# A change to a kernel

A Trainium2 kernel in raw Bass. Each change is traced through the code before it is run; then its result is given, and at the end why.

## The inputs

From the reference program:

~~~python
D_MODEL = 1024
BATCH = 1
SEQ = 256
DEPTH = 1
N_META = 16
NORM_EPS = 1e-6
HG_HEADS = 8
HG_DK = D_MODEL // HG_HEADS
HG_DV = D_MODEL // HG_HEADS
HG_WIDTH = HG_HEADS * HG_DK
HG_CHUNK = 16
MLA_HEADS = 8
QK_NOPE = 128
QK_ROPE = 64
V_HEAD = 128
Q_LORA = 256
KV_LORA = 256
ROPE_THETA = 10000.0
ATTN_BLOCK = 128
FFN_HIDDEN = ((8 * D_MODEL + 3 * 256 - 1) // (3 * 256)) * 256
IN_SIZES = (HG_WIDTH, HG_WIDTH, HG_WIDTH, HG_WIDTH,
            Q_LORA, KV_LORA, QK_ROPE,
            D_MODEL, D_MODEL)
IN_COLS = sum(IN_SIZES)
DEPTH_2 = 2
D_MIX = D_MODEL
D_CONV = D_MIX // 2
CONV_WIDTH = 31
N_HEADS = 8
HEAD_DIM = 64
D_ATTN = N_HEADS * HEAD_DIM
N_IDX_HEADS = 8
IDX_DIM = 64
TOPK_MAX = 256
Q_BLOCK = 64
POS_BLOCK = 128
LN_EPS = 1e-5
IDX_SCALE = IDX_DIM ** -0.5
IDX_W_SCALE = N_IDX_HEADS ** -0.5
DEEPNORM_ALPHA = (2.0 * DEPTH_2) ** 0.25
DEEPNORM_BETA = (8.0 * DEPTH_2) ** -0.25
D_IN = sum(IN_SIZES_2)
_drawn_inputs = setup_inputs
def setup_inputs(seed=0):
    out = dict(first_inputs(seed))
    for name, value in second_inputs(seed + 1).items():
        if name != "x":
            out[name + "_2"] = value
    return out
def setup_inputs(seed=0):
    import zlib
    import numpy as np
    out = dict(_drawn_inputs(seed))
    spreads = {}
    factors = {'b_gate': 6.228,
     'lb_logits': 2.87,
     'q_a_norm_g': 4.014,
     'kv_a_norm_g': 3.595,
     'ffn_post_g': 2.691,
     'conv_b_2': 8.0,
     'conv_ln_g_2': 8.0,
     'conv_ln_b_2': 8.0,
     'post_ln_g_2': 3.706,
     'post_ln_b_2': 4.009}
    for name, (base, spread) in spreads.items():
        noise = np.random.default_rng([zlib.crc32(name.encode()), seed]).standard_normal(out[name].shape)
        drawn = base * np.exp(spread * noise) if base else spread * noise
        out[name] = __import__('jax').numpy.asarray(drawn.astype(out[name].dtype))
    for name, factor in factors.items():
        out[name] = (out[name] * factor).astype(out[name].dtype)
    return out
~~~

## The kernel

This version passes the check below. Parts that the changes do not touch are left out, as marked.

~~~python
from contextlib import ExitStack
import numpy as np
import concourse.bass as bass
from concourse import mybir
F32 = mybir.dt.float32
F32R = mybir.dt.float32r
U32 = mybir.dt.uint32
ALU = mybir.AluOpType
ACT = mybir.ActivationFunctionType
P = 128
META = 16
SEQ = 256
L = META + SEQ
D = 1024
DC = D // P
# ... lines 16 to 28 left out
DEPTH2 = 2
# ... lines 30 to 38 left out
ALPHA = (2.0 * DEPTH2) ** 0.25
COL2 = dict(a=0, g=512, zc=1024, q=1536, k=2048, v=2560, za=3072, qi=3584, ki=4096)
KEY_CHUNKS = [(0, 128), (128, 128), (256, 16)]
# ... lines 42 to 49 left out
def shape_constants():
    c = np.zeros((P, N_CONST), np.float32)
    def put(name, a):
        at, n = CONST[name]
        c[:a.shape[0], at:at + n] = a
# ... lines 55 to 97 left out
for _l in range(DEPTH2):
    for _n, _k in (("g", 1), ("a", 1), ("g", 2), ("a", 2)):
        STREAM += [(f"L{_l}{_n}{_k - 1}", 1)]
    STREAM += [(f"L{_l}kw", 4)]
    for _n, _k in (("qi", 2), ("q", 2), ("k", 2), ("v", 2), ("zc", 2), ("za", 2), ("wo", 4)):
        STREAM += items(f"L{_l}{_n}", _k)
def pieces(item):
# ... lines 105 to 108 left out
    if item[2:] == "kw":
# ... lines 110 to 113 left out
def by_halves(item):
    return item[:1] == "L" and item[2:] != "kw" and item[2:-1] in ("q", "k", "qi")
# ... lines 116 to 133 left out
def part(name, c):
    return f"{name}{c // 2}", c % 2
# ... lines 136 to 152 left out
    at = 0
# ... lines 154 to 157 left out
TURN_AT = {3: 0, 4: 1, 5: 2}
ORDER = [(n, i) for n, k in (("c0", 2), ("c1", 2), ("kpe", 1)) for i in range(k)]
# ... lines 160 to 179 left out
for _l in range(DEPTH2):
    ORDER += [part(f"L{_l}{n}", 2 * j + i) for j in range(2) for n in ("g", "a") for i in range(2)]
    ORDER += [(f"L{_l}kw", 0), part(f"L{_l}qi", 0), (f"L{_l}kw", 1)]
    ORDER += [part(f"L{_l}{n}", i) for n, i in [("qi", 1), ("qi", 2), ("qi", 3)] + IDX_FIRST + IDX_FILL]
    for _i, (_n, _m) in enumerate(ROPE_FILL):
        ORDER += [part(f"L{_l}{_n}", _m)] + ([(f"L{_l}vt", TURN_AT[_i])] if _i in TURN_AT else [])
    ORDER += [part(f"L{_l}{n}", i) for s in range(DSA_N[_l] + DSA_LAG + 1) for n, i, _, end in z_chunks(_l, s) if end == DC]
    ORDER += [part(f"L{_l}wo", c) for c in range(DC)]
CHUNK = {c: i for i, c in enumerate(ORDER)}
# ... lines 189 to 195 left out
    PREV[_it] = _last[_s]
    _last[_s] = _it
ENDS = {g: SPLIT[x] for x, g in CHUNK.items() if x in SPLIT}
BANK = [_g % 2 for _g in range(len(ORDER))]
for _h in range(HEADS):
    BANK[CHUNK["vT", _h]], BANK[CHUNK["kT", _h]] = 2 + _h % 4, 2 + _h % 2
    BANK[CHUNK["S", _h]], BANK[CHUNK["o", _h]] = 4 + _h % 2, 6 + _h % 2
PS_AT = [0] * len(ORDER)
FFI_BANKS = (0, 1, 3, 4, 5, 6)
for _c in range(DC):
    BANK[CHUNK[part("hgo", _c)]] = (6, 7, 0, 1)[_c % 4]
    BANK[CHUNK[part("mix", _c)]] = 4 + _c % 4
    PS_AT[CHUNK[part("mix", _c)]] = _c // 4 * SEQ
    BANK[CHUNK["ffo", _c]] = 4 + _c % 4
    PS_AT[CHUNK["ffo", _c]] = _c // 4 * SEQ
for _i in range(4):
# ... lines 212 to 217 stand in the diff
OUT, _outs = [], dict(chunk_out=0, gated=0, h_mid=0, h_ready=0, state=0, lo_by_dve=4)
GATED = ["L0a0", "L0a1", "L1a0", "L1a1"] + [f"ffi{2 * _j + 1}" for _j in range(FFN_ITEMS)]
for _n, _m in ORDER:
    _by = "gated" if _n in GATED else "h_mid" if _n.startswith("mix") else "h_ready" if _n == "ffo" \
        else "state" if _n == "S" else "lo_by_dve" if _n.startswith("hgo") else "chunk_out"
    if _n[2:-1] == "wo":
        OUT.append(("pln_z", pln(int(_n[1]), f"z{2 * int(_n[-1]) + _m}")))
        continue
    _outs[_by] += 1
    OUT.append((_by, _outs[_by]))
MLA_USED = dict(wqb0=("wqb", 9), wqb1=("wqb", 11), wkvb0=("wkvb", 10), wkvb1=("wkvb", 13))
def bass_blocks(nc, a, out):
    ctx = ExitStack()
    with ctx:
        def sb(name, shape, dt=F32):
            return ctx.enter_context(nc.sbuf_tensor(name, shape, dt))
        sems = {}
        def sem(name):
            if name not in sems:
                sems[name] = ctx.enter_context(nc.semaphore(name))
            return sems[name]
# ... lines 239 to 255 left out
        def in_zone(name, at, *shape):
            return nc.alloc_sbuf_tensor_at(name, [P, *shape], F32R, offset=zone_at + 4 * at)
        sq = sb("sq", [P, 2, L])
        nrm = sb("nrm", [P, 2, L])
        class Zone:
            def __init__(self, t, at=0):
                self.t, self.at = t, at
            def __call__(self, *shape):
                n = int(np.prod(shape))
                v = self.t[:, self.at:self.at + n]
                self.at += n
                if len(shape) == 2:
                    v = v.rearrange("p (a b) -> p a b", b=shape[1])
                if len(shape) == 3:
                    v = v.rearrange("p (a b c) -> p a b c", b=shape[1], c=shape[2])
                return v
        PS = ctx.enter_context(nc.psum_tensor("PS", [P, 8, 512], F32))
# ... lines 273 to 324 left out
        gained_at = z.at
        q2, k2 = z(4, L), z(4, L)
        assert z.at <= 10752, z.at
        with_gain = dict(post=Zone(zoneB)(DC, SEQ), fpost=Zone(zoneA, gained_at)(DC, SEQ))
        token_sums, token_inv, inv_wide = PS[:, 2:4, SEQ], small[:, 62:64], PS[:, 2, 0:SEQ]
        z = Zone(zoneB)
        q2r = z(4, L)
        v2 = z(3, HEADS * HD)
        szc, sza = z(CC, L), z(CC, L)
        o_tok = Zone(zoneB, z.at)(2, HEADS * HD)
        relu = z(2, L)
        score = z(2, L)
        rope2_a = z(2, L)
        sel = z(2, L)
        top8 = z(2, 8)
        at2_s, at2_p, at2_pt = z(2, L), z(DSA_LAG + 1, 3 * P), z(2, 3 * P)
        at2_min, at2_sum = z(DSA_N[0]), z(DSA_N[0])
# ... lines 342 to 348 stand in the diff
        vT2 = keep[:, 0:4 * L].rearrange("p (c t) -> p c t", c=4)
        assert z.at <= 13440, z.at
        out_tok = zoneA[:, 0:2 * D].rearrange("p (t d) -> p t d", t=2)
        x_tok = zoneB[:, 8992:8992 + 2 * D].rearrange("p (t d) -> p t d", t=2)
        m_tok = zoneB[:, 8992 + 2 * D:8992 + 4 * D].rearrange("p (t d) -> p t d", t=2)
        x_nrm = zoneB[:, 4224:4224 + 3 * D].rearrange("p (t d) -> p t d", t=3)
        x_sums, x_rs = small[:, 48:51], small[:, 52:55]
        last_mean, last_sq, last_inv = small[:, 56:58], small[:, 58:60], small[:, 60:62]
        g_rows, b_rows = u_t[:, :, :].rearrange("p a b -> p (a b)")[:, 0:D], keep[:, 0:D]
        BY_POOL = [(0, 0, 0, 512), (1, 1, 0, 256), (1, 1, 256, 256)]
        STORES = [(0, 0, 0, 512, "lo_L1y", DC + 1), (1, 0, 0, 512, "out_ready", 1), (0, 1, 0, 256, "out_ready", 2),
                  (1, 1, 0, 256, "lo_L1y", DC + 2), (0, 1, 256, 256, "out_ready", 3), (1, 1, 256, 256, "lo_L1y", DC + 3)]
        sums_7 = PS[:, BANK[CHUNK[part(f"L{DEPTH2 - 1}wo", DC - 2)]], SEQ:SEQ + 4]
        sums_1, seven = (PS[:, 3, 2 * P:2 * P + 2], PS[:, 2, 0:2]), meta_rows[:, 0:4]
        def block_at(t, half):
            return PS[:, 4 + 2 * t + half, :]
        def slot(name):
# ... lines 366 to 380 left out
        def out_of_psum(eng, name, m=0):
            by, count = OUT[CHUNK[name, m]]
            eng.wait_ge(sem(by), count)
# ... lines 384 to 397 left out
        def _(sp):
# ... lines 399 to 401 left out
            def free(name):
                before = PREV[name]
                if before in MLA_USED:
                    sp.wait_ge(sem("chunk_done"), CHUNK[MLA_USED[before]] + 1)
# ... lines 406 to 411 left out
            def load(name, w, n):
                k = w.shape[1]
# ... lines 414 to 448 left out
            for l in range(DEPTH2):
# ... lines 450 to 453 left out
                free(f"L{l}kw")
                dst = slot(f"L{l}kw")[:, 0:DC * P].rearrange("p (k n) -> p k n", k=DC)
                for at, c0 in ((0, 0), (32, 40), (64, 32), (96, 32)):
                    full(f"L{l}kw", sp.dma_start(dst[:, :, at:at + 32], w2[:, :, COL2["ki"] + c0:COL2["ki"] + c0 + 32]))
                for n in ("qi", "q", "k", "v", "zc", "za"):
# ... lines 459 to 461 left out
            sp.wait_ge(sem("chunk_done"), CHUNK[f"L{DEPTH2 - 1}vt", 2] + 1)
            for dst, name in ((g_rows, "post_ln_g_2"), (b_rows, "post_ln_b_2")):
                row = a[name][DEPTH2 - 1]
                sp.dma_start(dst, bass.AP(tensor=row.tensor, offset=row.offset, ap=[[0, P], [1, D]]))\
                    .then_inc(sem("rows_in"), 16)
            for t, half, c0, n, ready, count in STORES:
                sp.wait_ge(sem(ready), count)
# ... lines 469 to 472 left out
        def _(pe):
# ... lines 474 to 478 left out
            def done(ins):
                ins.then_inc(sem("chunk_done"), 1)
            def linear(g, lhs, rhs, n, k=DC, rows=P, ready=None):
                bank_free(g)
                for i in range(k):
                    if ready:
                        ready(i)
# ... lines 486 to 493 left out
            def chunk(name, m, x, t0=0, ready=None, free=None, first=0, end=DC):
                g = CHUNK[name, m]
                split_ready(SPLIT[name, m])
                if free:
                    pe.wait_ge(*free)
                else:
                    bank_free(g)
                _, hi_w, lo_w = piece_views(SPLIT[name, m])
                hi_x, lo_x = x
                n = hi_x.shape[2] - t0
                rows = hi_w.shape[2]
                for i in range(first, end):
                    if ready:
                        ready(i)
                    last = three(PS[0:rows, BANK[g], PS_AT[g]:PS_AT[g] + n], hi_w[:, i, :], lo_w[:, i, :],
                                 hi_x[:, i, t0:], lo_x[:, i, t0:], i == 0, i == DC - 1)
                if end == DC:
                    done(last)
            def chunks_together(names, x, t0, high, ready, tail=2):
                hi_x, lo_x = x
                n = hi_x.shape[2] - t0
# ... lines 515 to 521 left out
                def step(side, i):
                    out_, hi_w, lo_w = side
                    return three(out_, hi_w[:, i, :], lo_w[:, i, :], hi_x[:, i, t0:], lo_x[:, i, t0:],
                                 i == 0, i == DC - 1)
                for i in range(DC - tail):
                    high(i)
                    for out_, hi_w, lo_w in sides:
                        mm(out_, hi_w[:, i, :], hi_x[:, i, t0:], start=(i == 0), stop=False)
                        mm(out_, lo_w[:, i, :], hi_x[:, i, t0:], start=False, stop=False)
                    ready(i)
                    for out_, hi_w, lo_w in sides:
                        mm(out_, hi_w[:, i, :], lo_x[:, i, t0:], start=False, stop=False)
                for side in sides:
                    for i in range(DC - tail, DC):
                        ready(i)
# ... lines 537 to 551 left out
            def linear_norm(tag, chunks):
                for chunk in chunks:
                    chunk()
# ... lines 555 to 567 left out
            X = (x_hi, x_lo)
# ... lines 569 to 610 left out
            for c in range(2, 4):
                chunk(*part("c", c), X)
            chunk("kpe", 0, X)
            for c in range(HEADS):
                chunk(*part("hg", c), X, META)
# ... lines 616 to 625 left out
            for h in range(HEADS):
                if h % 4 == 0:
                    w_ready(pe, f"wqb{h // 4}")
                linear(CHUNK["wqb", h], lambda i: wq[h // 4][:, i, h % 4, 0:NOPE], lambda i: c_nrm[:, i, META:L], SEQ,
                       k=2, ready=lambda i: pe.wait_ge(sem("c_nrm"), i + 1))
# ... lines 631 to 639 left out
            def rope(tag, i, src, bank):
                if i >= 2:
                    pe.wait_ge(sem(f"{tag}_roped"), i - 1)
                rows, n = src.shape
# ... lines 644 to 646 left out
            for h in range(HEADS):
                if h % 4 == 0:
                    w_ready(pe, f"wkvb{h // 4}")
                linear(CHUNK["wkvb", h], lambda i: wkv[h // 4][:, i, h % 4, 0:NOPE], lambda i: c_nrm[:, 2 + i, :], L,
                       k=2, ready=lambda i: pe.wait_ge(sem("c_nrm"), 2 + i + 1))
                if h >= 3:
                    out_of_psum(pe, "wqb", 11)
                    rope("mla", h - 3, qpe[:, h - 3, :] if h < 7 else kpe[:, :], 6)
            pe.wait_ge(sem("c_nrm"), 8)
            for half in range(2):
                split_ready(SPLIT[f"wkvb{half}", 0])
                _, hi_w, lo_w = piece_views(SPLIT[f"wkvb{half}", 0])
                for x, (t0, n) in enumerate(KEY_CHUNKS):
                    g = CHUNK["wkvb", HEADS + 3 * half + x]
                    bank_free(g)
                    for i in range(2):
                        last = three(PS[0:n, BANK[g], 0:4 * VDIM], c_hi[:, i, t0:t0 + n], c_lo[:, i, t0:t0 + n],
# ... lines 664 to 699 left out
            out_of_psum(pe, "wkvb", HEADS - 1)
            for s in range(MLA_N + 2):
                if s == 1:
                    pe.wait_ge(sem("mla_pads"), 2)
                    out_of_psum(pe, "wkvb", 13)
                attention_step(s, "mla", MLA_STEPS, mla_scores, mla_out, att_p, att_pt, "probs", 1, (6, 7))
                if s < MLA_N:
                    chunk(*part("hg", HEADS + s), X)
                else:
                    chunk(*part("gate", s - MLA_N), X, META)
            for h in range(HEADS):
                for c in TURN_FILL.get(h, ()):
                    chunk(*part("gate", c), X, META)
# ... lines 713 to 718 left out
            for c in TURN_FILL[HEADS]:
                chunk(*part("gate", c), X, META)
            out_of_psum(pe, "vT", HEADS - 1)
            for lv in range(LEVELS + 1):
                for half in range(2):
# ... lines 724 to 733 left out
                    chunk(*LEVEL_FILL[2 * lv + half], X, META)
            pe.wait_ge(sem("level_ready"), 2 * LEVELS + 4)
            for h in range(HEADS):
# ... lines 737 to 740 left out
                if h % 2:
                    chunk(*part("hg", 28 + h // 2), X, META)
                    for i in (h - 1, h):
                        g = CHUNK["S", i]
                        bank_free(g)
                        out_of_psum(pe, "kT", i)
# ... lines 747 to 755 left out
            for h in range(HEADS):
# ... lines 757 to 764 left out
                if h == 3:
                    head_sums(0)
                    head_sums(1)
                    chunks_together([part("mlo", 0), part("mlo", 1)], X, META, high_ready("mla"), x_ready("mla"))
                if h in (5, 7):
                    chunk(*part("mlo", h // 2), X, META)
                    head_sums(h // 2)
            for c in range(4, DC):
                chunk(*part("mlo", c), X, META)
            chunks_together([part("hgo", c) for c in range(2)], (y_hi, y_lo), 0, high_ready("hg"),
                            lambda i: pe.wait_ge(sem("lo_hg" if i < 4 else "lo_by_dve"), i % 4 + 1))
            for c in range(2, DC):
                chunk(*part("hgo", c), (y_hi, y_lo))
            linear_norm("post", [lambda: chunks_together([part("mix", c) for c in range(2)], X, META, high_ready("mix"),
                                                          lambda i: pe.wait_ge(sem("lo_by_dve"), 4 + i + 1))]
                        + [lambda c=c: chunk(*part("mix", c), X, META, free=(sem("sq_post"), c - 3) if c >= 4 else None)
# ... lines 781 to 794 left out
            chunks_together([part("ffi", c) for c in range(3)], X, META, high_ready("fpre"),
# ... lines 796 to 800 left out
            for c in range(3, 4 * FFN_ITEMS):
                chunk(*part("ffi", c), X, META)
            def ffo_chunk(c):
# ... lines 804 to 808 left out
                for q in range(4):
# ... lines 810 to 812 left out
                    for i in range(hi_w.shape[1]):
# ... lines 814 to 816 left out
                        last = three(PS[:, BANK[g], PS_AT[g]:PS_AT[g] + SEQ], hi_w[:, i, :], lo_w[:, i, :], hid_hi[:, k, :], hid_lo[:, k, :],
                                     k == 0, k == FC - 1)
                    if q < 3:
                        last.then_inc(sem("piece_done"), 1)
                done(last)
            linear_norm("fpost", [lambda c=c: ffo_chunk(c) for c in range(DC)])
            for l in range(DEPTH2):
                T = f"L{l}"
                q_from = 0 if l == 0 else META
                n_q = L - q_from
                bank_free(CHUNK[part(f"{T}g", 1)])
                if l == 0:
                    turns_over(1, BANK[CHUNK[part(f"{T}g", 1)]])
                    inverse_turned(2)
                turns_over(10 if l else 3, BANK[CHUNK[part(f"{T}g", 1)]])
                chunks_together([part(f"{T}g", 0), part(f"{T}g", 1), part(f"{T}a", 0)], X, 0, high_ready(f"{T}h"),
                                x_ready("L0h") if l == 0 else
# ... lines 834 to 843 stand in the diff
                        for t in range(2):
# ... lines 845 to 850 stand in the diff
                pe.wait_ge(sem("ki_twin"), 32 * (l + 1))
                pe.wait_ge(sem("pads"), l + 1)
                for s in range(16):
                    t, h = divmod(s, HEADS)
                    q0, nq, nk = Q_TILES[t]
                    if s >= 2:
                        pe.wait_ge(sem("relu"), 16 * l + s - 1)
                    if s % HEADS == 2:
                        pe.wait_ge(sem("score"), 16 * l + s - 1)
                    mm(PS[:, 2 + s % 2, 0:nk], qir[:, h // 2, q0:q0 + nq], kir[:, h % 2, 0:nk], start=True, stop=True)\
                        .then_inc(sem("idx"), 1)
                    if s % 2:
                        n, m = IDX_FILL[s // 2]
                        chunk(*part(f"{T}{n}", m), X, q_from if n == "q" else 0)
                for i, (n, m) in enumerate(ROPE_FILL):
                    chunk(*part(f"{T}{n}", m), X, 0 if n == "v" else q_from)
                    if i in TURN_AT:
                        t0, n = KEY_CHUNKS[TURN_AT[i]]
                        g = CHUNK[f"{T}vt", TURN_AT[i]]
                        bank_free(g)
                        out_of_psum(pe, *part(f"{T}v", 3))
                        for c in range(4):
                            last = nc.tensor.transpose(PS[0:n, BANK[g], c * P:(c + 1) * P], vT2[:, c, t0:t0 + n], ident)
                        done(last)
                def dsa_attention(i):
                    A = f"{T}att"
                    if i < DSA_N[l]:
# ... lines 878 to 883 left out
                        if i < DSA_TILES:
                            last = mm(b, q2r[:, h // 2, q0:q0 + P], k2r[:, h, 0:nk], start=True, stop=True)
# ... lines 886 to 916 left out
                pe.wait_ge(sem("q_roped"), 8 * l + 7)
                out_of_psum(pe, f"{T}vt", 2)
                bank_free(CHUNK[part(f"{T}za", 2)])
                pe.wait_ge(sem("acc_out"), 2 * l + 1)
                for s in range(DSA_N[l] + DSA_LAG + 1):
                    dsa_attention(s)
                    if s == CLN_STEP[l] + 2:
                        pe.wait_ge(sem("cln_added"), 4 * l + 2)
                        mm(PS[:, 7, 0:n_q], mean_of(CONV_C), nrm[:, 1, 0:n_q], start=True, stop=True)\
                            .then_inc(sem("cln_mean"), 1)
                    if s == CLN_STEP[l] + 6:
                        pe.wait_ge(sem("cln_added"), 4 * l + 4)
                        mm(PS[:, 7, 0:n_q], mean_of(CONV_C), cln_sq[:, 0, 0:n_q], start=True, stop=True)\
# ... lines 930 to 932 left out
                    for n, m, first, end in z_chunks(l, s):
                        chunk(*part(f"{T}{n}", m), X, q_from, first=first, end=end)
# ... lines 935 to 947 left out
                chunks_together([part(f"{T}wo", c) for c in range(2)], X, q_from,
# ... lines 949 to 952 left out
                if l == DEPTH2 - 1:
                    break
                for c in range(2, DC):
                    chunk(*part(f"{T}wo", c), X, q_from)
# ... lines 957 to 970 left out
            def sums_of_seven(end):
                pe.wait_ge(sem("pln_z"), pln(DEPTH2 - 1, "pq"[end] + f"{DC - 2}"))
# ... lines 973 to 987 left out
            for c in range(2, DC - 1):
                chunk(*part(f"{T}wo", c), X, META)
                turn_out(c - 2)
            turn_out(DC - 3)
            chunk(*part(f"{T}wo", DC - 1), X, META, ready=beside_last)
            pe.wait_ge(sem("pln_z"), pln(DEPTH2 - 1, "z7"))
            sums_of_last(zT, 0)
            pe.wait_ge(sem("pln_sq"), DC * DEPTH2)
# ... lines 996 to 998 left out
        def _(pool):
# ... lines 1000 to 1014 left out
            def first_taps(l, c):
# ... lines 1016 to 1019 left out
                out_of_psum(pool, f"L{l}a{c // 2}", c % 2)
# ... lines 1021 to 1051 left out
            pool.wait_ge(sem("chunk_done"), CHUNK["start", DC + 1] + 1)
# ... lines 1053 to 1080 left out
            for l in range(DEPTH2):
# ... lines 1082 to 1110 left out
                for c in range(DC):
# ... lines 1112 to 1115 left out
                    sub(x_lo[:, c, q_from:L], ycat[:, c, q_from:L], x_hi[:, c, q_from:L], ALU.subtract)\
                        .then_inc(sem(f"lo_{T}y"), 1)
                lo_piece(SPLIT[f"{T}wo1", 1])
                lo_items(f"{T}wo2", f"L{l + 1}g0" if l + 1 < DEPTH2 else f"{T}wo3")
                if l + 1 < DEPTH2:
# ... lines 1121 to 1127 left out
        def _(act):
            af = nc.scalar.activation
            def take(name, m, dst, f=ACT.Copy, rows=P, c0=0, n=L, view=None, count=True, ahead=True, first=0, **kw):
                g = CHUNK[name, m]
                act.wait_ge(sem("chunk_done"), g + 1)
                src = PS[first:rows, BANK[g], PS_AT[g] + c0:PS_AT[g] + c0 + n]
                ins = af(dst, view(src) if view else src, f, **kw)
                if count:
                    ins.then_inc(sem("chunk_out"), 1)
                    if g in ENDS and ahead:
                        round_piece(ENDS[g] + PAIRS)
            def round_after(name, m):
                g = CHUNK[name, m]
                act.wait_ge(sem("chunk_done"), g + 1)
                round_piece(ENDS[g] + PAIRS)
            def round_piece(i):
                if i < len(PIECES):
                    w_ready(act, PIECES[i][0])
                    for src, hi_w, _ in half_views(i):
                        ins = af(hi_w, src, ACT.Copy)
# ... lines 1148 to 1151 left out
            def split(tag, c, dst, src, ready):
                act.wait_ge(*ready)
                af(dst, src, ACT.Copy).then_inc(sem(f"hi_{tag}"), 1)
# ... lines 1155 to 1159 left out
            def std(tag, sums, bank, eps, dst, guard=None):
# ... lines 1161 to 1164 left out
                af(dst, PS[:, bank, 0:dst.shape[1]], ACT.Sqrt, bias=eps).then_inc(sem(f"std_{tag}"), 1)
            def keep_gained(tag, c, g, gain):
                if c < DC - 1:
                    act.wait_ge(sem("chunk_done"), g + 1)
                    af(with_gain[tag][:, c, :], PS[:, BANK[g], PS_AT[g]:PS_AT[g] + SEQ], ACT.Copy, scale=vec(gain, c))
# ... lines 1170 to 1185 left out
            for half in range(2):
                cols_ = slice(512 * half, 512 * half + 512)
                af(x_nrm[:, 0, cols_], x_tok[:, 0, cols_], ACT.Copy, scale=x_rs[:, 0:1]).then_inc(sem(f"x_nrm{half}"), 1)
            act.wait_ge(sem("cols_in"), 16)
            for c in range(DC):
                act.wait_ge(sem("x_turned"), c + 1)
                af(x_hi[:, c, :], PS[:, turn_bank(c), 0:L], ACT.Copy, scale=vec("mix_pre_g", c)).then_inc(sem("hi_pre"), 1)
            for i in range(BY_DVE, PAIRS):
                round_piece(i)
            for i in range(4):
                t0 = META if i < 2 else 0
                take(*part("c", i), c_raw[:, i, t0:L], n=L - t0)
            take("kpe", 0, kpe)
            for tag, first, t0 in (("cq", 0, META), ("ckv", 2, 0)):
                for c in range(2):
                    def ready():
                        out_of_psum(act, *part("c", first + c))
                        if tag == "ckv":
                            act.wait_ge(sem("sum_cq"), 2)
                    squares(tag, c, c_raw[:, first + c, t0:L], ready, L - t0)
                std(tag, 2, 2 + first // 2, eps_rms, nrm[:, first // 2, t0:L],
# ... lines 1207 to 1219 left out
            for h in range(HEADS):
                take("wkvb", h, kn[:, h, :])
                if h == 0:
                    out_of_psum(act, *part("hg", HEADS - 1))
# ... lines 1224 to 1227 left out
            for half in range(2):
                for x, (t0, n) in enumerate(KEY_CHUNKS):
# ... lines 1230 to 1233 left out
            def attention_step(i, tag, steps, s_buf, p_buf, pt_buf, r_buf, o_of, lag, late):
# ... lines 1235 to 1246 left out
                if 0 <= j < n:
# ... lines 1248 to 1252 left out
                    af(pt_buf[:, j % 2, 0:width], PS[:, 4 + j % 2, 0:width], ACT.Copy).then_inc(sem(f"{tag}_pt_out"), 1)
                j = i - lag - 1
                if 0 <= j < n:
# ... lines 1256 to 1258 left out
                    if late:
                        act.wait_ge(sem(f"{tag}_inv"), j + 1)
                        af(dst, PS[0:nq, 6, 0:HD], ACT.Copy, scale=r_buf[0:nq, j % 8, 1:2])\
                            .then_inc(sem(f"{tag}_o_out"), 1)
                    else:
                        af(dst, PS[:, 6 + j % 2, 0:nq], ACT.Copy).then_inc(sem(f"{tag}_o_out"), 1)
                if i < n and late:
                    exp()
                if i < n and not late:
                    h, q0, nq, nk = steps[i]
                    act.wait_ge(sem(f"{tag}_inv"), i + 1)
                    af(p_buf[0:nq, i % (lag + 1), 0:nk], p_buf[0:nq, i % (lag + 1), 0:nk], ACT.Copy,
# ... lines 1271 to 1288 left out
            out_of_psum(act, *part("hg", 2 * HEADS - 1))
# ... lines 1290 to 1314 left out
            def take_head(h):
                g = CHUNK["o", h]
                act.wait_ge(sem("chunk_done"), g + 1)
# ... lines 1318 to 1321 left out
            for h in range(HEADS):
                act.wait_ge(sem("mla_o_out"), 2 * h + 2)
                af(x_hi[:, h, META:L], o_mla[:, h, :], ACT.Copy).then_inc(sem("hi_mla"), 1)
# ... lines 1325 to 1346 left out
            for c in range(DC):
                g = CHUNK[part("mix", c)]
                keep_gained("post", c, g, "mix_post_g")
                squares("post", c, PS[:, BANK[g], PS_AT[g]:PS_AT[g] + SEQ],
                        lambda: act.wait_ge(sem("chunk_done"), g + 1), SEQ, added=True)
# ... lines 1352 to 1360 left out
            for c in range(DC):
                act.wait_ge(sem("h_mid"), c + 1)
                if c % 2:
                    af(u_t[:, c // 2, 0:SEQ], hT[:, c, META:L], ACT.Copy, scale=vec("ffn_pre_g", c))
                af(x_hi[:, c, META:L], hT[:, c, META:L], ACT.Copy, scale=vec("ffn_pre_g", c)).then_inc(sem("hi_fpre"), 1)
# ... lines 1366 to 1385 left out
            for c in range(DC):
# ... lines 1387 to 1391 left out
                squares("fpost", c, PS[:, BANK[g], PS_AT[g]:PS_AT[g] + SEQ],
                        lambda: act.wait_ge(sem("chunk_done"), g + 1), SEQ, added=True)
# ... lines 1394 to 1398 left out
            for l in range(DEPTH2):
                T = f"L{l}"
                q_from = 0 if l == 0 else META
                n_q = L - q_from
                def take_acc(pair):
                    act.wait_ge(sem(f"{T}tap"), 2 * TAPS * (pair + 1))
                    af(acc[:, 2 * pair:2 * pair + 2, META:L], PS[:, 6 + pair, :].rearrange("p (c t) -> p c t", c=2),
                       ACT.Copy).then_inc(sem("acc_out"), 1)
# ... lines 1407 to 1410 left out
                        round_after(*part(f"{T}a", c))
                def swap(dst, src):
                    for half in range(2):
                        af(dst[64 * half:64 * half + 64, :], src[64 - 64 * half:P - 64 * half, :], ACT.Copy)
                def beside_chunk(i, name, m, n):
                    g = CHUNK[name, m]
                    act.wait_ge(sem("chunk_done"), g + 1)
                    if i < 2:
                        out_of_psum(act, *part(f"{T}a", 0))
                    else:
                        act.wait_ge(sem("i_roped"), 5 * l + i - 1)
                    src = PS[:, BANK[g], 0:n]
                    swap(PS[:, 4 + (5 * l + i) % 2, 0:n], src)
                    straight = PS[:, 2 + (5 * l + i) % 2, 0:n]
                    if i:
                        take(name, m, straight, n=n)
                    else:
                        af(straight, src, ACT.Copy)
                        take(name, m, kiT[32:HD, :], n=n, rows=HD, first=32)
                beside_chunk(0, f"{T}kw", 0, L)
                beside_chunk(1, *part(f"{T}qi", 0), n_q)
                take(f"{T}kw", 1, idx_w, n=64, view=lambda s: s.rearrange("p (t n) -> p t n", t=2)[:, :, 24:32],
                     scale=IDX_W_SCALE)
                for i in range(1, 4):
                    beside_chunk(1 + i, *part(f"{T}qi", i), n_q)
                    if i == 1:
                        act.wait_ge(sem("i_roped"), 5 * l + 1)
                        act.wait_ge(sem("pads"), l + 1)
                        for r in (0, 64):
                            act.dma_start(kir[r + 32:r + 64, 1, :], kir[r:r + 32, 0, :]).then_inc(sem("ki_twin"), 16)
# ... lines 1441 to 1453 stand in the diff
                for s in range(16):
                    t, h = divmod(s, HEADS)
                    nk = Q_TILES[t][2]
                    act.wait_ge(sem("idx"), 16 * l + s + 1)
                    if s >= 2:
                        act.wait_ge(sem("score"), 16 * l + s - 1)
                    b = PS[:, 2 + s % 2, 0:nk]
                    af(relu[:, s % 2, 0:nk] if h else b, b, ACT.Relu, scale=IDX_SCALE)\
                        .then_inc(sem("relu"), 1)
                    if s % 2:
                        take_proj(*IDX_FILL[s // 2])
                    if s == 7:
                        take_acc(0)
                def part_heads(m):
                    act.wait_ge(sem("q_roped"), 8 * l + 5 + m)
# ... lines 1469 to 1479 stand in the diff
                    if i == 7:
                        part_heads(1)
                    if i >= 4 and l == 0:
                        act.wait_ge(sem("q_roped"), i - 3)
                        for h in (2 * (i - 4), 2 * (i - 4) + 1):
                            af(meta_q[:, h // 2, h * META:(h + 1) * META], q2r[:, h // 2, 0:META], ACT.Copy,
                               scale=head_rows[h % 2]).then_inc(sem("meta_q"), 1)
                def dsa_attention(i):
                    A = f"{T}att"
                    j = i - DSA_LAG
                    if 0 <= j < DSA_N[l]:
                        width = dsa_step(j)[2]
                        act.wait_ge(sem(f"{A}_pt"), j + 1)
                        if j >= DSA_TILES:
                            af(meta_pt[0:META, :], PS[0:META, 4 + j % 2, 0:P], ACT.Copy).then_inc(sem(f"{A}_pt_out"), 1)
                        else:
                            if j >= 2:
                                act.wait_ge(sem(f"{A}_o"), j - 1)
                            af(at2_pt[:, j % 2, 0:width], PS[:, 4 + j % 2, 0:width], ACT.Copy).then_inc(sem(f"{A}_pt_out"), 1)
# ... lines 1499 to 1505 left out
                for s in range(DSA_N[l] + DSA_LAG + 1):
# ... lines 1507 to 1509 left out
                    if s == DSA_N[l]:
                        out_of_psum(act, *part(f"{T}zc", 3))
# ... lines 1512 to 1514 left out
                    if s == DSA_N[l] + DSA_LAG:
                        for c in range(CC):
                            act.wait_ge(sem("cln_scaled"), CC * l + c + 1)
                            af(ycat[:, c, q_from:L], acc[:, c, q_from:L], ACT.Silu, scale=vec("conv_ln_g_2", 4 * l + c),
# ... lines 1519 to 1521 left out
                    if s == CLN_STEP[l] + 4:
                        for c in range(CC):
                            act.wait_ge(sem("cln_centred"), CC * l + c + 1)
                            af(cln_sq[:, c, 0:n_q], acc[:, c, q_from:L], ACT.Square).then_inc(sem(f"sq_{T}cln"), 1)
                    if s == CLN_STEP[l] + 6:
                        std(f"{T}cln", 1, 7, eps_ln, PS[:, 7, 0:n_q])
                    for n, m, _, end in z_chunks(l, s):
# ... lines 1529 to 1531 left out
                        take(*part(f"{T}{n}", m), (szc if n == "zc" else sza)[:, m, q_from:L],
                             ACT.Silu if last else ACT.Copy, n=n_q, ahead=not last)
                        if last:
                            out_of_psum(act, *part(f"{T}za", 2))
                            af(sza[:, 0:3, q_from:L], sza[:, 0:3, q_from:L], ACT.Silu).then_inc(sem("z_gates"), 1)
                for c in range(CC, DC):
                    act.wait_ge(sem("y"), y_at(l, f"y{c}"))
                    af(x_hi[:, c, q_from:L], ycat[:, c, q_from:L], ACT.Copy).then_inc(sem(f"hi_{T}y"), 1)
                round_piece(SPLIT[f"{T}wo1", 1])
                warm(ACT.Sqrt)
                for c in range(DC):
                    act.wait_ge(sem("pln_z"), pln(l, f"z{c}" if c else "d0"))
                    af(z_sq[:, c, q_from:L], zT[:, c, q_from:L], ACT.Square).then_inc(sem("pln_sq"), 1)
                    if l == DEPTH2 - 1:
                        af(hT[:, c, META:L], zT[:, c, META:L], ACT.Copy, scale=vec("post_ln_g_2", 8 * l + c))\
# ... lines 1547 to 1549 left out
                if l == DEPTH2 - 1:
                    act.wait_ge(sem("last_var"), 1)
                    af(last_sq, last_sq, ACT.Sqrt, bias=eps_ln).then_inc(sem("last_std"), 1)
                    for t, half, c0, n in BY_POOL:
                        act.wait_ge(sem("out_centred"), t + 2)
                        at = slice(half * 512 + c0, half * 512 + c0 + n)
                        af(out_tok[:, t, at], block_at(t, half)[:, c0:c0 + n], ACT.Copy, scale=last_inv[:, t:t + 1])\
# ... lines 1557 to 1559 left out
                af(sq[:, 0, 0:n_q], PS[:, 5, 0:n_q], ACT.Square).then_inc(sem("pln_m2"), 1)
                round_after(*part(f"{T}wo", DC - 1))
                act.wait_ge(sem("pln_z"), pln(l, "var"))
                af(sq[:, 1, 0:n_q], sq[:, 1, 0:n_q], ACT.Sqrt, bias=eps_ln).then_inc(sem("std_pln"), 1)
# ... lines 1564 to 1569 left out
        def _(dve):
# ... lines 1571 to 1621 left out
            for tag, b, first, name, t0 in (("cq", 0, 0, "q_a_norm_g", META), ("ckv", 1, 2, "kv_a_norm_g", 0)):
                rstd(tag, 1, nrm[:, b, t0:L])
                for c in range(2):
                    v.scalar_tensor_tensor(out=c_nrm[:, first + c, t0:L], in0=c_raw[:, first + c, t0:L],
                                           scalar=vec(name, c), in1=nrm[:, b, t0:L],
# ... lines 1627 to 1633 left out
            def rope(tag, i, src, dsts, t0, n, ta, bank):
                rows = src.shape[0]
                rot_, cos_ = PS[0:rows, bank + i % 2, 0:n], ta[0:rows, i % 2, 0:n]
                v.tensor_tensor(cos_, src, cosT[0:rows, t0:t0 + n], ALU.mult)
                dve.wait_ge(sem(f"{tag}_rope"), i + 1)
                v.tensor_tensor(rot_, rot_, sinT[0:rows, t0:t0 + n], ALU.mult).then_inc(sem(f"{tag}_rope_out"), 1)
                dve.wait_ge(sem(f"{tag}_rope_out"), i + 1)
                at = 0
                for dst in dsts:
                    r = slice(at, at + dst.shape[0])
                    ins = v.tensor_tensor(dst, ta[r, i % 2, 0:n], PS[r, bank + i % 2, 0:n], ALU.add)
                    at += dst.shape[0]
                ins.then_inc(sem(f"{tag}_roped"), 1)
            def rope_cos(i, src, t0, n):
                v.tensor_tensor(rope2_a[:, i % 2, 0:n], src, cosT[:, t0:t0 + n], ALU.mult)
            def rope_sin(tag, i, k, src, dsts, t0, n):
                swapped = PS[:, 4 + i % 2, 0:n]
                v.tensor_tensor(swapped, src, sin2T[:, t0:t0 + n], ALU.mult).then_inc(sem(f"{tag}_rope_out"), 1)
                dve.wait_ge(sem(f"{tag}_rope_out"), k + 1)
                for at, dst in dsts:
                    r = slice(at, at + dst.shape[0])
                    ins = v.tensor_tensor(dst, rope2_a[r, i % 2, 0:n], PS[r, 4 + i % 2, 0:n], ALU.add)
                ins.then_inc(sem(f"{tag}_roped"), 1)
            dve.wait_ge(sem("late_in"), 48)
            out_of_psum(dve, "wqb", 11)
# ... lines 1659 to 1701 left out
            out_of_psum(dve, "vT", HEADS - 1)
# ... lines 1703 to 1756 left out
            for h in range(HEADS):
                g = CHUNK["S", h]
                dve.wait_ge(sem("chunk_done"), g + 1)
# ... lines 1760 to 1762 left out
            def gate_mla(c):
                out_of_psum(dve, *part("mlo", c))
# ... lines 1765 to 1788 left out
            dve.wait_ge(sem("chunk_done"), CHUNK["mlo3", 1] + 1)
            for c in range(DC):
                g = CHUNK[part("hgo", c)]
                dve.wait_ge(sem("chunk_done"), g + 1)
# ... lines 1793 to 1797 left out
            def bank_of(name, c):
                g = CHUNK[name(c)]
                return PS[:, BANK[g], PS_AT[g]:PS_AT[g] + SEQ]
            def add_normed(tag, name, gain, count, by, then=None):
# ... lines 1802 to 1813 left out
                def added(c, behind):
                    dve.wait_ge(sem("dve_order"), order[0] - behind)
                    if by == "h_mid":
                        out_of_psum(dve, "x", c // 2)
# ... lines 1818 to 1842 left out
            def scaled(j, up_):
                g = CHUNK[ffi_chunk(j, up_)]
                y = PS[:, BANK[g], 0:SEQ]
                dve.wait_ge(sem("chunk_done"), g + 1)
                return y, v.tensor_tensor(y, y, nrm[:, 1, 0:SEQ], ALU.mult)
            for j in range(0, FC, 2):
                for i in (j, j + 1):
                    scaled(i, 0)[1].then_inc(sem("f_gate"), 1)
                for i in (j, j + 1):
                    y, ins = scaled(i, 1)
                    link(ins)
                    out_of_psum(dve, *ffi_chunk(i, 0))
# ... lines 1855 to 1863 left out
            for l in range(DEPTH2):
                T = f"L{l}"
                q_from = 0 if l == 0 else META
                n_all = L - q_from
# ... lines 1868 to 1878 left out
                def gate_u(c):
                    out_of_psum(dve, *part(f"{T}g", c))
                    g = CHUNK[part(f"{T}a", c)]
                    dve.wait_ge(sem("chunk_done"), g + 1)
# ... lines 1883 to 1891 left out
                for i in range(5):
                    taps(at, TAPS_AT_ROPE[i])
                    at = TAPS_AT_ROPE[i]
                    if i == 0:
                        dve.wait_ge(sem("pads"), l + 1)
                        out_of_psum(dve, f"{T}kw", 0)
                        dsts, t0 = [(r, kir[r:r + 32, 0, :]) for r in (0, 64)], 0
                    else:
                        out_of_psum(dve, *part(f"{T}qi", i - 1))
                        dsts, t0 = [(0, qir[:, i - 1, q_from:L])], q_from
                    k = 5 * l + i
                    rope_cos(k, PS[:, 2 + k % 2, 0:L - t0], t0, L - t0)
                    rope_sin("i", k, k, PS[:, 4 + k % 2, 0:L - t0], dsts, t0, L - t0)
                for s in range(16):
                    t, h = divmod(s, HEADS)
                    q0, nq, nk = Q_TILES[t]
                    dve.wait_ge(sem("relu"), 16 * l + s + 1)
                    if s:
                        dve.wait_ge(sem("score"), 16 * l + s)
                    total = PS[:, 4 + t, 0:nk]
                    v.scalar_tensor_tensor(out=total if h < HEADS - 1 else score[:, t, 0:nk], in0=relu[:, s % 2, 0:nk] if h else PS[:, 2 + s % 2, 0:nk],
                                           scalar=idx_w[:, t, h:h + 1], in1=cst(CAUSAL[q0]) if h == 0 else total,
                                           op0=ALU.mult, op1=ALU.add).then_inc(sem("score"), 1)
                    if s in TAPS_AT_IDX:
                        taps(at, TAPS_AT_IDX[s])
                        at = TAPS_AT_IDX[s]
                dve.wait_ge(sem("score"), 16 * (l + 1))
                def top_round(r):
                    for t in range(2):
                        nk = Q_TILES[t][2]
                        v.max(top8[:, t, :], score[:, t, 0:nk]).then_inc(sem("top"), 1)
                    for t in range(2):
                        nk = Q_TILES[t][2]
                        dve.wait_ge(sem("top"), 4 * (ROUNDS * l + r) + 2)
                        if r == ROUNDS - 1 and TOPK % 8:
                            link(v.memset(top8[:, t, TOPK % 8:8], NEG))
                        v.match_replace(score[:, t, 0:nk], in_to_replace=top8[:, t, :], in_values=score[:, t, 0:nk],
# ... lines 1929 to 1945 stand in the diff
                    dve.wait_ge(sem("q_roped"), 8 * l + 7 + t)
                    link(v.tensor_scalar(b, score[:, t, 0:nk], NEG, NEG, ALU.not_equal, ALU.mult))
                    link(v.tensor_tensor(sel[:, t, 0:nk], b, cst(CAUSAL[q0]), ALU.min))
                for r in range(ROUNDS):
                    top_round(r)
                    if r:
                        q_cos(r - 1)
                        if r < ROUNDS - 1:
                            taps(at, TAPS_AT_TOP[r])
                            at = TAPS_AT_TOP[r]
                            q_sin(r - 1)
                selected(0)
                def centre(tag, count, src, bank_):
                    dve.wait_ge(sem("cln_mean"), l + 1)
                    for c in range(count):
                        v.tensor_tensor(src(c), src(c), PS[:, bank_, 0:n_all], ALU.subtract).then_inc(sem("cln_centred"), 1)
                def scale(tag, count, src):
                    rstd(tag, 1, PS[:, 7, 0:n_all])
                    dve.wait_ge(sem(f"sq_{tag}"), count)
                    for c in range(count):
                        v.tensor_tensor(src(c), src(c), PS[:, 7, 0:n_all], ALU.mult).then_inc(sem("cln_scaled"), 1)
# ... lines 1967 to 2006 left out
                for name in Y_ORDER[:2 * CC]:
                    c = int(name[-1])
                    if name[0] == "y":
                        dve.wait_ge(sem("c_silu"), CC * l + c + 1)
                        v.tensor_tensor(ycat[:, c, q_from:L], ycat[:, c, q_from:L], szc[:, c, q_from:L], ALU.mult)\
                            .then_inc(sem("y"), 1)
                    else:
                        dve.wait_ge(sem("chunk_done"), CHUNK[f"{T}za1", 1] + 1)
                        dve.wait_ge(sem("y"), y_at(l, f"y{c}"))
                        v.tensor_copy(x_hi[:, c, q_from:L], ycat[:, c, q_from:L]).then_inc(sem("y"), 1)
                dve.wait_ge(sem("z_gates"), 2 * l + 2)
                out_of_psum(dve, *part(f"{T}za", 3))
                for c in range(CC):
                    dve.wait_ge(sem("o_turned"), 4 * l + c + 1)
                    v.tensor_tensor(ycat[:, CC + c, q_from:L], PS[:, TURN_BANKS[c], q_from:L], sza[:, c, q_from:L],
                                    ALU.mult).then_inc(sem("y"), 1)
                n = n_all
# ... lines 2024 to 2027 left out
                if l == DEPTH2 - 1:
# ... lines 2029 to 2038 left out
                def shifted(c):
                    dve.wait_ge(sem("chunk_done"), CHUNK[part(f"{T}wo", c)] + 1)
# ... lines 2041 to 2043 left out
                dve.wait_ge(sem("chunk_done"), CHUNK[part(f"{T}wo", 0)] + 1)
# ... lines 2045 to 2065 left out
                if l == DEPTH2 - 1:
# ... lines 2067 to 2069 left out
                if l == DEPTH2 - 1:
# ... lines 2071 to 2130 left out
def kernel(**inputs):
# ... lines 2132 to 2137 left out
    for name in _INS + ["constants", "columns"]:
# ... lines 2139 to 2141 left out
        args[name] = nc.dram_tensor(f"in_{name}", arr.shape, _mybir.dt.from_np(arr.dtype), kind="ExternalInput").ap()
# ... lines 2143 to 2146 left out
~~~

## The check

Each version is built for the chip and then run in the instruction-level simulator with its race detector on. The run must end, and the outputs must be finite and agree with the reference within bounds. A version can fail by a data race, a semaphore race, a deadlock, NaN or inf, wrong values, a read of memory that it has not written, or a refusal by the build. The simulator fills memory that was never written with NaN and refuses most reads of bytes that still belong to an earlier tile. The race detector takes semaphore waits and drains, with what follows from them, as order. Queue order serves between TensorE's matmuls and transposes, except in the row-tile case below; on another engine it does not order a compute instruction's write after an earlier compute instruction's read, whatever the distance. It also counts as data races, when nothing orders them, two engines on one PSUM bank and 32-partition quadrant, reads included; two matmuls from different row tiles of one tiling mode into one bank and quadrant; and two Pool instructions in which different Q7 cores both read or both write the same 16 partitions, the cores being counted from each operand's start partition. A wait on an engine's compute instruction covers its earlier compute instructions. Most reads of SBUF or PSUM bytes last written under another tensor's name are refused, padding included.

## Change 1, to the kernel above

~~~diff
--- before.py
+++ after.py
@@ -212,6 +212,10 @@
     BANK[CHUNK["x", _i]] = (0, 1, 3, 0)[_i]
 for _l in range(DEPTH2):
     BANK[CHUNK[part(f"L{_l}a", 0)]] = 3
+for _l in range(DEPTH2):
+    _g = CHUNK[f"L{_l}kw", 1]
+    for _p in range(_g, CHUNK[f"L{_l}wo3", 1] + 1):
+        BANK[_p] = (_p + 1) % 2
 for _c in range(4 * FFN_ITEMS):
     BANK[CHUNK[part("ffi", _c)]] = FFI_BANKS[_c % len(FFI_BANKS)]
 BEFORE = [max([_p for _p in range(_g) if BANK[_p] == BANK[_g]], default=None) for _g in range(len(ORDER))]
@@ -342,7 +346,6 @@
         meta_q, meta_pt = z(4, P), z(P)
         ycat = z(DC, L)
         zT = ycat
-        q2s, k2s = ycat[:, 0:4, :], ycat[:, 4:8, :]
         z_sq = Zone(zoneB, 4 * L + 3 * HEADS * HD)(DC, L)
         meta_taps = [u_t[:, :, :].rearrange("p a b -> p (a b)")[:, i * META * TAPS:(i + 1) * META * TAPS]
                      .rearrange("p (t j) -> p t j", j=TAPS) for i in range(2)]
@@ -834,10 +837,8 @@
                                 lambda i: pe.wait_ge(sem("lo_L1h"), i) if i else pe.wait_ge(sem("pln_z"), pln(0, "l0")))
                 for n, m in (("a", 1), ("g", 2), ("g", 3), ("a", 2), ("a", 3)):
                     chunk(*part(f"{T}{n}", m), X)
-                chunk(f"{T}kw", 0, X)
-                for m in range(5):
-                    chunk(*part(f"{T}qi", m) if m < 4 else part(f"{T}q", 0), X, q_from)
-                    if m == 0:
+                def turn_weights(i):
+                    if i == DC // 2:
                         out_of_psum(pe, f"{T}kw", 0)
                         g = CHUNK[f"{T}kw", 1]
                         bank_free(g)
@@ -845,6 +846,10 @@
                             last = nc.tensor.transpose(PS[:, BANK[g], 32 * t:32 * t + 32],
                                                        kiT[32:HD, META + t * P:META + (t + 1) * P], ident[32:HD, 32:HD])
                         done(last)
+                chunk(f"{T}kw", 0, X)
+                for m in range(5):
+                    chunk(*part(f"{T}qi", m) if m < 4 else part(f"{T}q", 0), X, q_from,
+                          ready=turn_weights if m == 1 else None)
                 chunk(*part(f"{T}q", 1), X, q_from)
                 pe.wait_ge(sem("i_roped"), 5 * (l + 1))
                 out_of_psum(pe, *part(f"{T}a", 0))
@@ -1441,13 +1446,6 @@
                 def take_proj(n, m):
                     dst = dict(q=q2[:, m, q_from:L], k=k2[:, m, :], v=vT2[:, m, :], zc=szc[:, m, q_from:L],
                                za=sza[:, m, q_from:L])[n]
-                    if n in ("q", "k"):
-                        g = CHUNK[part(f"{T}{n}", m)]
-                        act.wait_ge(sem("chunk_done"), g + 1)
-                        if n == "q":
-                            swap(q2s[:, m, q_from:L], PS[:, BANK[g], 0:n_q])
-                        else:
-                            swap(k2s[:, m, :], PS[:, BANK[g], 0:L])
                     take(*part(f"{T}{n}", m), dst, n=L if n in ("k", "v") else n_q)
                 for n, m in IDX_FIRST:
                     take_proj(n, m)
@@ -1469,11 +1467,25 @@
                     for h in (2 * m, 2 * m + 1):
                         ins = af(k2r[:, h, :], k2[:, m, :], ACT.Copy, scale=head_rows[h % 2])
                     ins.then_inc(sem("k_parted"), 1)
+                def beside_q(i):
+                    if i >= 2:
+                        act.wait_ge(sem("q_roped"), 8 * l + i - 1)
+                    src = q2[:, i, q_from:L] if i < 4 else k2[:, i - 4, :]
+                    n = src.shape[1]
+                    swap(PS[:, 4 + i % 2, 0:n], src)
+                    af(PS[:, 2 + i % 2, 0:n], src, ACT.Copy).then_inc(sem("beside"), 1)
+                out_of_psum(act, *part(f"{T}k", 3))
+                act.wait_ge(sem("relu"), 16 * (l + 1))
+                act.wait_ge(sem("score"), 16 * (l + 1))
+                for i in range(2):
+                    beside_q(i)
                 for i, (n, m) in enumerate(ROPE_FILL):
                     take_proj(n, m)
                     if i in TURN_AT:
                         rows = KEY_CHUNKS[TURN_AT[i]][1]
                         take(f"{T}vt", TURN_AT[i], v2[0:rows, TURN_AT[i], :], rows=rows, n=512)
+                    if i < 6:
+                        beside_q(i + 2)
                     if i == 6:
                         warm(ACT.Exp)
                         part_heads(0)
@@ -1929,17 +1941,15 @@
                                         imm_value=NEG).then_inc(sem("top"), 1)
                     dve.wait_ge(sem("top"), 4 * (ROUNDS * l + r) + 4)
                 def q_cos(i):
-                    out_of_psum(dve, *part(f"{T}{'q' if i < 4 else 'k'}", i % 4))
-                    if i < 4:
-                        rope_cos(i, q2[:, i, q_from:L], q_from, n_all)
-                    else:
-                        rope_cos(i, k2[:, i - 4, :], 0, L)
+                    dve.wait_ge(sem("beside"), 8 * l + i + 1)
+                    t0 = q_from if i < 4 else 0
+                    rope_cos(i, PS[:, 2 + i % 2, 0:L - t0], t0, L - t0)
                 def q_sin(i):
                     m = i % 4
                     if i < 4:
-                        rope_sin("q", i, 8 * l + i, q2s[:, m, q_from:L], [(0, q2r[:, m, q_from:L])], q_from, n_all)
+                        rope_sin("q", i, 8 * l + i, PS[:, 4 + i % 2, 0:n_all], [(0, q2r[:, m, q_from:L])], q_from, n_all)
                     else:
-                        rope_sin("q", i, 8 * l + i, k2s[:, m, :], [(0, k2[:, m, :])], 0, L)
+                        rope_sin("q", i, 8 * l + i, PS[:, 4 + i % 2, 0:L], [(0, k2[:, m, :])], 0, L)
                 def selected(t):
                     q0, nq, nk = Q_TILES[t]
                     b = sel[:, t, 0:nk] if t else PS[:, 4, 0:nk]
~~~

### Trace

1. The diff, hunk by hunk.
 - Banks: every chunk from `kw`,1 through `wo3`,1 of each layer gets `BANK = (_p + 1) % 2`. `BEFORE` is built afterwards.
 - `q2s, k2s`, views of `ycat`, are removed.
 - PE: the `kw`,1 transposes move from after `qi`,0 into the middle of `qi`,1 through `ready=turn_weights`.
 - ACT `take_proj`: the swaps from PSUM into `q2s`/`k2s` go.
 - ACT: new `beside_q(i)` writes PSUM banks `4 + i % 2` and `2 + i % 2` and increments `beside`. It is called for i = 0, 1 and then i+2 in the `ROPE_FILL` loop.
 - DVE: `q_cos` waits on `beside` and reads bank `2 + i % 2`. `q_sin` works in place in bank `4 + i % 2`.

2. Bank renumbering. Let `kw`,1 have index g. `ORDER` gives `kw`,0 = g-2, `qi`,0 = g-1, `qi`,1 = g+1. Their banks are g%2 for `kw`,0, (g+1)%2 for `qi`,0, (g+1)%2 for `kw`,1 and g%2 for `qi`,1. The transposes therefore use the bank of `qi`,0 while `qi`,1 accumulates in the other. The accumulation of `qi`,1 is split around them at i == 4. Does a transpose's `first_mm` clear bits of the open group? The Trainium skill's PSUM page puts the zero region at one bank, so the other bank's partial sum survives.

3. Can the moved transposes deadlock? `bank_free(g)` looks to `qi`,0. ACT takes that in `beside_chunk(1, ...)`, which waits for `a`,0 and its own chunk and not for `kw`,1. `qi`,1 itself looks to `kw`,0, taken by `beside_chunk(0, ...)`. PE finishes `kw`,1 before `qi`,1, so the `chunk_done` counts still follow `ORDER`. ACT takes `kw`,0, `qi`,0, `kw`,1, `qi`,1 in that order, matching `OUT`. This closes.

4. The far end of the renumbering. `wo3`,1 at index p has bank (p+1)%2, and layer 1's `g0`,0 at p+1 has the same bank. `BEFORE` names `wo3`,1 for it, so its guard becomes that chunk's `pln_z`. `g0`,1 falls back to `wo3`,0, which `bank_free(CHUNK[part(f"{T}g", 1)])` waits for before `turns_over`. The body of `chunks_together` that frees the banks is left out. `sums_7` takes its bank from `BANK`, so it follows. Nothing printed breaks.

5. Sources of `beside_q`. `q2[:, i, ...]` for i < 4 and `k2[:, i - 4, :]` are written by ACT's `take`. The `ROPE_FILL` loop on PE starts every non-v chunk at `q_from`, while k takes L columns, so k belongs to `IDX_FILL`. `out_of_psum(act, k,3)` before the first call waits for completed takes up to k3. The exact position of q2 and q3 in `IDX_FILL` is left out. ACT may read SBUF and write fp32 PSUM, so the operands are legal.

6. First trips. ACT waits for `relu` and `score` at 16(l+1), so the indexer has left banks 2 to 5. `beside_q(0)` fills banks 4 and 2, `beside_q(1)` fills 5 and 3. DVE at r = 1 waits `beside` >= 8l+1, and `q_cos(0)` reads bank 2. `q_sin(0)` multiplies bank 4 in place, then adds it into `q2r`. ACT works meanwhile in 5 and 3.

7. Reuse in the middle. `beside_q(2)` rewrites banks 4 and 2 after `q_roped` >= 8l+1, the end of rope 0. That covers `q_cos(0)` too, since a wait on an instruction covers earlier ones. `beside_q(7)`, called at i = 5, waits for 8l+6, the end of rope 5, before writing banks 5 and 3. Is k2 overwritten before its copy? `q_sin(4)` writes `k2[:, 0, :]` only after `beside` 8l+5, whose instruction follows both halves of the swap. This closes, in both layers.

8. Could ACT and DVE wait for each other? Rope j needs `beside` j+1, and `beside_q(j)` needs only rope j-2. `part_heads(0)` is at i = 6, after `beside_q(7)`. The `meta_q` waits, `q_roped` >= i-3, ask at most for rope 3 in layer 0. No cycle appears.

9. Bank 4 afterwards: `selected(0)` uses `PS[:, 4, 0:nk]`. It waits for `q_roped` >= 8l+7, the end of rope 6, the last rope in bank 4. Rope 7 is in bank 5. This closes.

10. Bank 3 afterwards: who orders the last `q_cos`? The loop calls `q_cos(r - 1)` for every r >= 1, but `q_sin(r - 1)` only for `r < ROUNDS - 1`. `selected(0)` follows the loop directly and waits for seven ropes, which fits ROUNDS = 9: cosines 0 to 7 and sines 0 to 6 in the loop. The seventh `q_roped` increment is then on `q_sin(6)`, before the ninth round and before `q_cos(7)`. `q_cos(7)` now reads `PS[:, 3, ...]`; formerly it read `k2` in SBUF.

11. PE enters the attention with `pe.wait_ge(sem("q_roped"), 8 * l + 7)`, plus `vt`,2, the bank of `za`,2 and `acc_out`. None follows `q_cos(7)`: `vt` and `acc_out` are ACT increments. The score line is `mm(b, q2r[...], k2r[:, h, 0:nk], start=True, stop=True)`. The definition of `b` and the per-step waits are left out. Banks 0/1 hold the z chunks, 4/5 the turned probabilities by `PS[:, 4 + j % 2, 0:width]`, and 7 the convolution statistics. That leaves 2/3 as the natural alternating pair for scores.

12. With that pair, step 0 writes bank 2, whose last read `q_cos(6)` precedes the seventh `q_roped`. Step 1 writes bank 3. Does head 1's `k2r` order it? `part_heads(0)` waits only for 8l+5, and sits after `beside_q(7)`, so ACT's write to bank 3 is ordered while DVE's read is not. The mask does not enter this matmul, so `selected` need not precede it. PE's write and DVE's read of bank 3 then lack an edge. That is both a write after a read and two engines on one bank × quadrant. The PSUM page says the chip neither arbitrates nor stalls there.

13. Weighing. The transposes, renumbering, `beside` handshake and bank 4 close on printed lines. The weak place is the last cosine: `q_roped` >= 8l+7 was enough while `q_cos(7)` touched only SBUF, and does not cover it as a reader of bank 3. The left-out score bank or a left-out wait could still save it. The forecast is a data race in PSUM bank 3 between the attention's second score matmul and DVE's `q_cos(7)`.

Verdict before the run: it fails with a data race (chance of passing: 33 in 100).

### Result

The version passed the check. It also gave the right result on a Trainium2 chip.

## Why change 1 passed

A near version failed with a data race:

~~~text
PsumBankConflict: PSUM bank conflict (core 0): PE WRITE(PS) and the earlier Activation READ(PS) both use PSUM bank 1, partitions 0-31, and nothing orders them: the earlier instruction is Activation instruction #536 and engine PE is only synchronized with Activation instructions through #533.
Prior Instruction I-9682 : ACT Activation wait:S[chunk_done]>=202 out=[dt.float32@PS_set+1536:[[4096, 128], [1, 272]]] in=[dt.float32@PS_set+512:[[4096, 128], [1, 272]], 0, 1, 0] func=ActivationFunctionType.Copy  update:S[chunk_out]++1
[cut]
~~~

From that version to this one:

~~~diff
--- before.py
+++ after.py
@@ -215,7 +215,6 @@
 for _l in range(DEPTH2):
     _g = CHUNK[f"L{_l}kw", 1]
-    for _p in range(_g + 1, CHUNK[f"L{_l}wo3", 1] + 1):
+    for _p in range(_g, CHUNK[f"L{_l}wo3", 1] + 1):
         BANK[_p] = (_p + 1) % 2
-    BANK[_g], PS_AT[_g] = 3, 304
 for _c in range(4 * FFN_ITEMS):
     BANK[CHUNK[part("ffi", _c)]] = FFI_BANKS[_c % len(FFI_BANKS)]
@@ -839,16 +838,17 @@
                 for n, m in (("a", 1), ("g", 2), ("g", 3), ("a", 2), ("a", 3)):
                     chunk(*part(f"{T}{n}", m), X)
-                chunk(f"{T}kw", 0, X)
-                for m in range(5):
-                    chunk(*part(f"{T}qi", m) if m < 4 else part(f"{T}q", 0), X, q_from)
-                    if m == 0:
+                def turn_weights(i):
+                    if i == DC // 2:
                         out_of_psum(pe, f"{T}kw", 0)
                         g = CHUNK[f"{T}kw", 1]
                         bank_free(g)
                         for t in range(2):
-                            at = PS_AT[g] + 32 * t
-                            last = nc.tensor.transpose(PS[:, BANK[g], at:at + 32],
+                            last = nc.tensor.transpose(PS[:, BANK[g], 32 * t:32 * t + 32],
                                                        kiT[32:HD, META + t * P:META + (t + 1) * P], ident[32:HD, 32:HD])
                         done(last)
+                chunk(f"{T}kw", 0, X)
+                for m in range(5):
+                    chunk(*part(f"{T}qi", m) if m < 4 else part(f"{T}q", 0), X, q_from,
+                          ready=turn_weights if m == 1 else None)
                 chunk(*part(f"{T}q", 1), X, q_from)
                 pe.wait_ge(sem("i_roped"), 5 * (l + 1))
@@ -1434,7 +1434,7 @@
                         take(name, m, kiT[32:HD, :], n=n, rows=HD, first=32)
                 beside_chunk(0, f"{T}kw", 0, L)
+                beside_chunk(1, *part(f"{T}qi", 0), n_q)
                 take(f"{T}kw", 1, idx_w, n=64, view=lambda s: s.rearrange("p (t n) -> p t n", t=2)[:, :, 24:32],
                      scale=IDX_W_SCALE)
-                beside_chunk(1, *part(f"{T}qi", 0), n_q)
                 for i in range(1, 4):
                     beside_chunk(1 + i, *part(f"{T}qi", i), n_q)
~~~

`OUT` numbers `chunk_out` in `ORDER`, where `qi`,0 stands before `kw`,1, so a wait for a chunk's count is sound only if ACT takes chunks in that order. This rule comes from the code. Here ACT runs `beside_chunk(1, *part(f"{T}qi", 0), n_q)` before `take(f"{T}kw", 1, ...)`.

The near version took `kw`,1 first. `chunk_done>=202` makes the ACT instruction's chunk 201. It copies 272 columns from bank 1 to bank 3, which fits `qi`,0 in layer 0. With `kw`,1 moved to bank 3, `qi`,2 (204, bank 1) has `qi`,0 as its `BEFORE`. `kw`,1's take already supplies that count, so `bank_free` passes while #536 may still be reading. #533 is likely `kw`,1's take and 534 and 535 the two swap halves. The PE writer is likely `qi`,2, since the message gives no id for it.

In this version `kw`,1 is in bank 1, freed by `qi`,0's take, and `qi`,2 waits for `kw`,1's take, which follows `qi`,0's. The transposes therefore need `qi`,0 out first; `turn_weights` places them at i == 4 of `qi`,1, in the other bank. That an overlap of engines on one bank and quadrant is an error is the Trainium skill's PSUM page and the message alike.

The trace in hindsight. Steps 12 and 13 went wrong. "That leaves 2/3 as the natural alternating pair for scores" assumed the bank of `b`, and step 13 built the forecast on it. No printed line puts the attention's score matmul in bank 3, so the printed code showed no pair of accesses without order. Step 10's finding stands: `q_cos(7)` follows the seventh `q_roped`, so PE's wait for `8 * l + 7` does not cover it. The race drawn from that was inference. The simulator accepted whatever order exists there, and the run does not say which line gives it.

Step 3 did reach the place the near version broke, noting that ACT takes `kw`,0, `qi`,0, `kw`,1, `qi`,1 "matching `OUT`". It stopped at deadlock and left out the next user of the bank, `qi`,2. In the near version `qi`,2 is guarded by `qi`,0's count, and only that order makes the count mean that `qi`,0 has been read; in this version it is guarded by `kw`,1's count, which is reached only after both takes.

To carry over. When a change moves chunks between PSUM banks under a shared completion count, check that the consuming engine takes them in the order that numbered the counts, and follow each bank to its next writer. Do not forecast a bank conflict from a bank that no printed line assigns.
